# A change to a kernel

A Trainium2 kernel in Tile for eight cores. Each change is traced through the code before it is run; then its result is given, and at the end why.

## The inputs

From the reference program:

~~~python
D_MODEL = 1024
BATCH = 1
SEQ = 256
DEPTH = 2
CONV_DIM = 512
CONV_WIDTH = 31
SB_HEADS = 8
SB_HEAD_DIM = 64
SB_DIM = SB_HEADS * SB_HEAD_DIM
SB_BLOCK = 128
GLA_HEADS = 4
GLA_DK = 128
GLA_DV = 128
GLA_KDIM = GLA_HEADS * GLA_DK
GLA_VDIM = GLA_HEADS * GLA_DV
GLA_GATE_RANK = 16
GLA_GATE_TAU = 16.0
GLA_CHUNK = 64
N_BRANCH = 3
IN_SIZES = (2 * CONV_DIM, 3 * SB_DIM, GLA_KDIM, GLA_KDIM, GLA_VDIM, GLA_VDIM, GLA_GATE_RANK, N_BRANCH * D_MODEL)
IN_COLS = 2 * CONV_DIM + 3 * SB_DIM + 2 * GLA_KDIM + 2 * GLA_VDIM + GLA_GATE_RANK + N_BRANCH * D_MODEL
D_FF = 2816
N_EXPERTS = 8
TOP_K = 2
D_FF_EXPERT = 3584
N_ADA = 6
EPS = 1e-6
kernel_name = 'hybrid_gated_conv_stickbreak_gla_moe'
_drawn_inputs = setup_float32
def setup_float32(seed: int = 0) -> dict:
    key = jax.random.key(0)
    ks = iter(jax.random.split(key, 40))
    def nrm(shape, scale):
        return jax.random.normal(next(ks), shape, jnp.float32) * scale
    def gain(shape):
        return 1.0 + nrm(shape, 0.02)
    L = DEPTH
    ND = (DEPTH + 1) // 2
    NM = DEPTH // 2
    return {
        'x': nrm((BATCH, SEQ, D_MODEL), 1.0),
        'c': nrm((BATCH, D_MODEL), 1.0),
        'ada_w': nrm((L, D_MODEL, N_ADA * D_MODEL), 0.5 * D_MODEL ** -0.5),
        'ada_b': nrm((L, N_ADA * D_MODEL), 0.02),
        'mix_pre_g': gain((L, D_MODEL)),
        'mix_post_g': gain((L, D_MODEL)),
        'ffn_pre_g': gain((L, D_MODEL)),
        'ffn_post_g': gain((L, D_MODEL)),
        'w_in': nrm((L, D_MODEL, IN_COLS), D_MODEL ** -0.5),
        'gla_a2': nrm((L, GLA_GATE_RANK, GLA_KDIM), GLA_GATE_RANK ** -0.5),
        'gla_a_b': nrm((L, GLA_KDIM), 0.02),
        'conv_dw': nrm((L, CONV_WIDTH, CONV_DIM), CONV_WIDTH ** -0.5),
        'conv_dw_b': nrm((L, CONV_DIM), 0.02),
        'conv_ln_g': gain((L, CONV_DIM)),
        'conv_ln_b': nrm((L, CONV_DIM), 0.02),
        'gla_norm_g': gain((L, GLA_VDIM)),
        'w_conv_out': nrm((L, CONV_DIM, D_MODEL), CONV_DIM ** -0.5),
        'w_sb_out': nrm((L, SB_DIM, D_MODEL), SB_DIM ** -0.5),
        'w_gla_out': nrm((L, GLA_VDIM, D_MODEL), GLA_VDIM ** -0.5),
        'w_o': nrm((L, D_MODEL, D_MODEL), D_MODEL ** -0.5),
        'ffn_w_gate': nrm((ND, D_MODEL, D_FF), D_MODEL ** -0.5),
        'ffn_w_up': nrm((ND, D_MODEL, D_FF), D_MODEL ** -0.5),
        'ffn_w_down': nrm((ND, D_FF, D_MODEL), D_FF ** -0.5),
        'router_w': nrm((NM, D_MODEL, N_EXPERTS), D_MODEL ** -0.5),
        'moe_w_gate': nrm((NM, N_EXPERTS, D_MODEL, D_FF_EXPERT), D_MODEL ** -0.5),
        'moe_w_up': nrm((NM, N_EXPERTS, D_MODEL, D_FF_EXPERT), D_MODEL ** -0.5),
        'moe_w_down': nrm((NM, N_EXPERTS, D_FF_EXPERT, D_MODEL), D_FF_EXPERT ** -0.5),
    }
def setup_float32(seed=0):
    import zlib
    import numpy as np
    out = dict(_drawn_inputs(seed))
    spreads = {}
    factors = {'mix_post_g': 2.83,
     'ffn_post_g': 4.062,
     'gla_a_b': 8.0,
     'conv_dw_b': 4.358,
     'conv_ln_g': 3.386,
     'gla_norm_g': 8.0}
    for name, (base, spread) in spreads.items():
        noise = np.random.default_rng([zlib.crc32(name.encode()), seed]).standard_normal(out[name].shape)
        drawn = base * np.exp(spread * noise) if base else spread * noise
        out[name] = __import__('jax').numpy.asarray(drawn.astype(out[name].dtype))
    for name, factor in factors.items():
        out[name] = (out[name] * factor).astype(out[name].dtype)
    return out
def setup_inputs():
    return {k: jnp.asarray(v).astype(jnp.bfloat16) for k, v in setup_float32(0).items()}
~~~

## The kernel

This version passes the check below. Parts that the changes do not touch are left out, as marked.

~~~python
from concourse import mybir
import concourse.bass as bass
F32 = mybir.dt.float32
BF = mybir.dt.bfloat16
H16 = mybir.dt.float16
AF = mybir.ActivationFunctionType
OP = mybir.AluOpType
AXL = mybir.AxisListType
AX = ("core_a", "core_b", "hbm")
HD = ("core_a", "core_b")
G8 = [list(range(8))]
EPS = 1e-6
def input_shard_spec():
    return {
        "ada_w": (None, None, AX),
        "ada_b": (None, AX),
        "gla_a2": (None, None, HD),
        "gla_a_b": (None, HD),
        "conv_dw": (None, None, AX),
        "conv_dw_b": (None, AX),
        "conv_ln_g": (None, AX),
        "conv_ln_b": (None, AX),
# ... lines 23 to 33 left out
    }
def bc_mid(ap, n):
    p, f = ap.shape
    return ap.unsqueeze(1).broadcast_to([p, n, f])
def bc_last(ap, n):
    p, f = ap.shape
    return ap.unsqueeze(2).broadcast_to([p, f, n])
def kernel(tc, ins, outs):
    nc = tc.nc
    V, A, P, PE = nc.vector, nc.scalar, nc.gpsimd, nc.tensor
# ... lines 44 to 48 left out
    wk = wk_cm.__enter__()
# ... lines 50 to 53 left out
    def ps(name, dt=F32, w=512):
        return psp.tile([128, w], dt, name=name, tag="bank")
    def dyn(w, base, width, stride):
        return w[:, bass.ds(pid * stride + base, width)].rearrange("(k p) f -> p k f", p=128)
    phase = [None, []]
    dep = mybir.DependencyInfo(mybir.DependencyClass.NoSync, mybir.DependencyReason.DATA)
    def ACT(o, i, f, **kw):
        r = A.activation(o, i, f, **kw)
        if f in (AF.Exp, AF.Ln, AF.Tanh) and phase[0] is not None:
            tc.add_manual_dep(r.ins, phase[0].ins.name, dep, reason="table phase")
            phase[1].append(r)
        return r
    def set_phase(nm):
        p = A.preload_act_table_set(nm)
        for r in phase[1]:
            tc.add_manual_dep(p.ins, r.ins.name, dep, reason="table phase")
        phase[0], phase[1] = p, []
    def sigmoid(o, x):
        V.tensor_scalar_max(o, x, -80.0)
        ACT(o, o, AF.Exp, scale=-1.0)
        ACT(o, o, AF.Ln, bias=1.0)
        ACT(o, o, AF.Exp, scale=-1.0)
    def sig_mul(o, e, x):
        V.tensor_scalar_add(e, e, 1.0)
        V.reciprocal(e, e)
        V.tensor_tensor(o, x, e, OP.mult)
    def rsqrt(o, i, eps, scale=1.0):
        ACT(o, i, AF.Ln, bias=eps, scale=scale)
        ACT(o, o, AF.Exp, scale=-0.5)
    set_phase("natural_log_exp_and_others")
    epst = cst.tile([128, 3], F32, name="epst")
    for i, v in enumerate((EPS, 1024 * EPS, 128 * EPS)):
        V.memset(epst[:, i:i + 1], v)
    onesf = cst.tile([128, 128], F32, name="onesf")
    V.memset(onesf[:], 1.0)
    negones = cst.tile([128, 128], F32, name="negones")
    V.memset(negones[:], -1.0)
    idf = cst.tile([128, 128], F32, name="idf")
    P.affine_select(out=idf[:], in_=onesf[:], pattern=[[-1, 128]], compare_op=OP.is_equal, fill=0.0, base=0, channel_multiplier=1)
    idb = cst.tile([128, 128], BF, name="idb")
    V.tensor_copy(idb[:], idf[:])
    idh = cst.tile([128, 128], H16, name="idh")
    V.tensor_copy(idh[:], idf[:])
    msk = cst.tile([128, 128], F32, name="msk")
    P.affine_select(out=msk[:], in_=onesf[:], pattern=[[1, 128]], compare_op=OP.is_gt, fill=0.0, base=0, channel_multiplier=-1)
    mneg = cst.tile([128, 128], BF, name="mneg")
    V.tensor_scalar(mneg[:], msk[:], 30000.0, -30000.0, OP.mult, OP.add)
    nu = cst.tile([128, 128], F32, name="nu")
    P.affine_select(out=nu[:], in_=negones[:], pattern=[[-1, 128]], compare_op=OP.is_ge, fill=0.0, base=0, channel_multiplier=1)
    nuh = cst.tile([128, 128], H16, name="nuh")
    V.tensor_copy(nuh[:], nu[:])
    noh = cst.tile([128, 128], H16, name="noh")
    V.memset(noh[:], -1.0)
    mg = cst.tile([128, 128], F32, name="mg")
    P.affine_select(out=mg[:], in_=onesf[:], pattern=[[1, 128]], compare_op=OP.is_ge, fill=0.0, base=0, channel_multiplier=-1)
    P.memset(mg[0:64, 64:128], 0.0)
    smk = cst.tile([128, 256], F32, name="smk")
    V.memset(smk[:], 1.0)
    V.memset(smk[:].rearrange("p (n c) -> p n c", n=4)[:, :, 0:1], 0.0)
    sel = cst.tile([128, 2], F32, name="sel")
# ... lines 114 to 116 left out
    sel8 = cst.tile([128, 8, 2], F32, name="sel8")
    V.tensor_copy(sel8[:], bc_mid(sel[:], 8))
    pst = ps("selt_ps")
    PE.transpose(pst[0:16, 0:128], sel8[:].rearrange("p r h -> p (r h)"), idf[:])
    selt = cst.tile([16, 128], F32, name="selt")
    V.tensor_copy(selt[:], pst[0:16, 0:128])
    ioi = cst.tile([128, 129], mybir.dt.int32, name="ioi")
    P.iota(ioi[:, 0:128], pattern=[[1, 128]], base=1, channel_multiplier=0)
    P.iota(ioi[:, 128:129], pattern=[[0, 1]], base=1, channel_multiplier=1)
    iof = cst.tile([128, 2, 128], H16, name="iof")
    V.tensor_copy(iof[:, 0, :], ioi[:, 0:128])
    V.tensor_scalar_add(iof[:, 1, :], iof[:, 0, :], 128.0)
    iop = cst.tile([128, 2], F32, name="iop")
    V.tensor_copy(iop[:, 0:1], ioi[:, 128:129])
    V.tensor_scalar_add(iop[:, 1:2], iop[:, 0:1], 128.0)
    selE = cst.tile([8, 8, 128], H16, name="selE")
    V.tensor_copy(selE[:], bc_last(idf[0:8, 0:8], 128))
    rowsA = cst.tile([20, 128], BF, name="rowsA")
    nc.sync.dma_start(out=rowsA[0:8, :], in_=ins["c"].rearrange("o (k p) -> (o k) p", p=128))
    nc.scalar.dma_start(out=rowsA[8:20, :], in_=ins["ada_b"].rearrange("l (k p) -> (l k) p", p=128))
    xt = wk.tile([128, 2, 1024], BF, name="xt", tag="pt")
    for j in range(2):
        nc.sync.dma_start(out=xt[:, j, :], in_=ins["x"][0, 128 * j:128 * j + 128, :])
    rows = cst.tile([64, 128], BF, name="rows")
    for i, n in enumerate(["mix_pre_g", "mix_post_g", "ffn_pre_g", "ffn_post_g"]):
        P.dma_start(out=rows[16 * i:16 * i + 16, :], in_=ins[n].rearrange("l (k p) -> (l k) p", p=128))
    rows2 = cst.tile([72, 128], BF, name="rows2")
    P.dma_start(out=rows2[0:62, 0:64], in_=ins["conv_dw"].rearrange("l j c -> (l j) c"))
    for i, n in enumerate(["conv_dw_b", "conv_ln_g", "conv_ln_b", "gla_norm_g"]):
        P.dma_start(out=rows2[62 + 2 * i:64 + 2 * i, 0:64], in_=ins[n][:, :])
    rows3 = cst.tile([2, 128], BF, name="rows3")
    P.dma_start(out=rows3[:], in_=ins["gla_a_b"][:, :])
    a2b = cst.tile([16, 2, 128], BF, name="a2b")
    P.dma_start(out=a2b[:], in_=ins["gla_a2"].rearrange("l r c -> r l c"))
    xo = wk.tile([32, 1024], BF, name="xo", tag="pr")
    nc.scalar.dma_start(out=xo[:], in_=ins["x"][0][bass.ds(pid * 32, 32), :])
    rwb = cst.tile([128, 8, 8], BF, name="rwb")
    adaw = [None, None]
    flight = []
    sync_dep = mybir.DependencyInfo(mybir.DependencyClass.Sync, mybir.DependencyReason.DATA)
    def LD(out, in_):
        r = nc.sync.dma_start(out=out, in_=in_)
        if phase[0] is not None:
            if len(flight) >= 3:
                tc.add_manual_dep(r.ins, flight[-3].ins.name, sync_dep, reason="few loads in flight")
            flight.append(r)
        return r
    NB = 12416
    def block():
        return wp.tile([128, NB], BF, name="blk", tag="blk", bufs=4)
    def part(b, o, *dims):
        n = 1
        for q in dims:
            n *= q
        v = b[:, o:o + n]
        if len(dims) == 2:
            return v.rearrange("p (a f) -> p a f", a=dims[0])
        return v.rearrange("p (a c f) -> p a c f", a=dims[0], c=dims[1])
    ablk = block()
    def load_ada(l):
        adaw[l] = part(ablk, 6144 * l, 8, 768)
        src = ins["ada_w"][l].rearrange("(k p) f -> p k f", p=128)
        for h in range(2):
            LD(adaw[l][:, 4 * h:4 * h + 4, :], src[:, 4 * h:4 * h + 4, :])
    W = [dict(), dict()]
    def load_mixer(l):
        w = ins["w_in"][l]
        d = W[l]
        hd = pid // 2
        d["b"] = block()
        d["n"] = 0
        def mk(nm, shape):
            n = 1
            for q in shape[1:]:
                n *= q
            d["n"] += n
            return part(d["b"], d["n"] - n, *shape[1:])
        d["mk"] = mk
        d["ag"] = mk("wag", [128, 8, 128])
        LD(d["ag"][:, :, 0:64], dyn(w, 0, 64, 64))
        LD(d["ag"][:, :, 64:128], dyn(w, 512, 64, 64))
        d["lr"] = mk("wlr", [128, 8, 80])
        LD(d["lr"][:, :, 0:64], dyn(w, 4096, 64, 64))
        LD(d["lr"][:, :, 64:80], w[:, 4608:4624].rearrange("(k p) f -> p k f", p=128))
        d["gk"] = mk("wgk", [128, 8, 128])
        LD(d["gk"][:], w[:, bass.ds(hd * 128 + 3072, 128)].rearrange("(k p) f -> p k f", p=128))
        d["gq"] = mk("wgq", [128, 8, 128])
        LD(d["gq"][:], w[:, bass.ds(hd * 128 + 2560, 128)].rearrange("(k p) f -> p k f", p=128))
        d["qk"] = mk("wqk", [128, 8, 128])
        LD(d["qk"][:, :, 0:64], dyn(w, 1024, 64, 64))
        LD(d["qk"][:, :, 64:128], dyn(w, 1536, 64, 64))
        d["v"] = mk("wv", [128, 8, 192])
        LD(d["v"][:, :, 0:64], dyn(w, 2048, 64, 64))
        LD(d["v"][:, :, 64:128], dyn(w, 3584, 64, 64))
        oth = hd * 256 + 64 - pid * 64
        oth = nc.s_assert_within(oth, 0, 448) if False else oth
        LD(d["v"][:, :, 128:192], w[:, bass.ds(nc.snap(oth + 3584, min_val=3584, max_val=4032), 64)].rearrange("(k p) f -> p k f", p=128))
        d["gt"] = mk("wgt", [128, 8, 3, 128])
        for c in range(3):
            LD(d["gt"][:, :, c, :], dyn(w, 4624 + 1024 * c, 128, 128))
    def load_outs(l):
        d = W[l]
        d["co"] = d["mk"]("wco", [128, 8, 128])
        src = ins["w_conv_out"][l].rearrange("(r c) f -> c r f", c=64)
        LD(d["co"][0:64], src)
        LD(d["co"][64:128], src)
        d["sg"] = d["mk"]("wsg", [128, 8, 128])
        LD(d["sg"][0:64], ins["w_sb_out"][l].rearrange("(r c) f -> c r f", c=64))
        LD(d["sg"][64:128], ins["w_gla_out"][l].rearrange("(r c) f -> c r f", c=64))
        d["o"] = d["mk"]("wo", [128, 8, 128])
        LD(d["o"][:], ins["w_o"][l].rearrange("(k p) f -> p k f", p=128))
    def load_ffn():
        d = W[0]
        fb = block()
        for n in ("gate", "up"):
            d[n] = part(fb, 2816 * (n == "up"), 8, 352)
            LD(d[n][:], ins["ffn_w_" + n][0].rearrange("(k p) f -> p k f", p=128))
        d["down"] = part(fb, 5632, 3, 1024)
        wd = ins["ffn_w_down"][0]
        LD(d["down"][:, 0:2, :], wd[0:256].rearrange("(k p) f -> p k f", p=128))
        LD(d["down"][0:96, 2, :], wd[256:352])
    MOE = []
    def load_moe(e):
        b = block()
        gu = part(b, 0, 8, 896)
        dn = part(b, 7168, 4, 1024)
        sg = ins["moe_w_gate"][0, e].rearrange("(k p) f -> p k f", p=128)
        su = ins["moe_w_up"][0, e].rearrange("(k p) f -> p k f", p=128)
        for h in range(2):
            ks = slice(4 * h, 4 * h + 4)
            LD(gu[:, ks, 0:448], sg[:, ks, :])
            LD(gu[:, ks, 448:512], su[:, ks, 384:448])
            LD(gu[:, ks, 512:896], su[:, ks, 0:384])
        wd = ins["moe_w_down"][0, e]
        LD(dn[:, 0:3, :], wd[0:384].rearrange("(k p) f -> p k f", p=128))
        LD(dn[0:64, 3, :], wd[384:448])
        return gu, dn
    load_ada(0)
    load_mixer(0)
    load_outs(0)
    load_ada(1)
    load_ffn()
    nc.sync.dma_start(out=rwb[:], in_=ins["router_w"][0].rearrange("(k p) e -> p k e", p=128))
    load_mixer(1)
    load_outs(1)
    for e in range(8):
        MOE.append(load_moe(e))
    vec = cst.tile([128, 84], F32, name="vec")
    prt = ps("rowsA_ps", BF, 128)
# ... lines 266 to 268 left out
    ce = cst.tile([128, 8], F32, name="ce")
    ACT(ce[:], cT, AF.Exp, scale=-1.0)
    cond = cst.tile([128, 8], F32, name="cond")
    sig_mul(cond[:], ce[:], cT)
    chl = cst.tile([128, 8, 2], H16, name="chl")
    V.tensor_copy(chl[:, :, 0], cond[:])
    V.tensor_tensor(chl[:, :, 1], cond[:], chl[:, :, 0], OP.subtract)
    prt1 = ps("rows_ps", BF, 128)
    PE.transpose(prt1[:, 0:64], rows[:], idb[0:64, 0:64])
    V.tensor_copy(vec[:, 0:64], prt1[:, 0:64])
    def gather(ev, mine, pattern, kind="repeat"):
        with tc.collective(replica_groups=G8, shared_outs=[ev], sems=1) as cc:
            (r,) = cc.sems
            inc = cc.remote_dma_broadcast_einops(ev, mine, remote_sem=r, **{kind: pattern})
            cc.wait_inc(r, inc, acquire=[ev])
    a2f = cst.tile([16, 2, 128], F32, name="a2f")
    def late_vectors():
        def after(r):
            tc.add_manual_dep(r.ins, ADA0[0].ins.name, dep, reason="behind the first ada")
# ... lines 288 to 292 left out
        vec2 = cst.tile([128, 72], F32, name="vec2")
        V.tensor_copy(vec2[:], prt2[:, 0:72])
        nvec2 = cst.tile([128, 72], F32, name="nvec2")
        V.tensor_scalar_mul(nvec2[:], vec2[:], -1.0)
        gng = cst.tile([128, 2], F32, name="gng")
        V.tensor_scalar_mul(gng[:], vec2[:, 68:70], float(128 ** 0.5))
        return vec2, nvec2, gng
    ADA0 = []
    MOD = [None, None]
    def ada(l):
# ... lines 303 to 306 left out
        m0 = wk.tile([128, 6], F32, name=f"m0_{l}")
        V.reduce_sum(m0[:], pm[:, 0:12].rearrange("p (j t) -> p j t", t=2), axis=AXL.X)
        ADA0.append(V.tensor_add(m0[:], m0[:], vec[:, 72 + 6 * l:78 + 6 * l]))
        mod = cst.tile([128, 8, 6], F32, name=f"mod{l}")
        gather(mod[:], m0[:], "R p f -> S p R f")
# ... lines 312 to 316 left out
        for nm, sc, gi in (("am", 8, 0), ("af", 32, 2)):
            t = cst.tile([128, 8], F32, name=f"{nm}{l}")
            V.scalar_tensor_tensor(t[:], m[:, sc:sc + 8], 1.0, g(gi), OP.add, OP.mult)
            d[nm] = t[:]
            t2 = cst.tile([128, 8], F32, name=f"{nm}x{l}")
            V.tensor_scalar_mul(t2[:], t[:], 32.0)
            d[nm + "32"] = t2[:]
        for nm, sc, gi in (("gm", 16, 1), ("gf", 40, 3)):
            t = cst.tile([128, 8], F32, name=f"{nm}{l}")
            V.scalar_tensor_tensor(t[:], m[:, sc:sc + 8], 32.0, g(gi), OP.mult, OP.mult)
            d[nm] = t[:]
        MOD[l] = d
    ss = wk.tile([128, 2], F32, name="ss")
    xn = wk.tile([128, 2, 1024], F32, name="xn", tag="big")
    for j in range(2):
        ACT(xn[:, j, :], xt[:, j, :], AF.Square, accum_out=ss[:, j:j + 1])
    rs0 = wk.tile([128, 2], F32, name="rs0")
    rsqrt(rs0[:], ss[:], epst[:, 0:1], 1.0 / 1024)
    for j in range(2):
        V.tensor_scalar_mul(xn[:, j, :], xt[:, j, :], rs0[:, j:j + 1])
    X = cst.tile([128, 8, 32], F32, name="X")
# ... lines 338 to 342 left out
    hT = wk.tile([128, 8, 8, 32], H16, name="hT", tag="hT", bufs=2)
    for k in range(8):
# ... lines 345 to 347 left out
        for j in range(2):
            PE.transpose(px[:, c0 + 128 * j:c0 + 128 * j + 128], xn[:, j, 128 * k:128 * k + 128], idf[:])
        pv = px[:, c0:c0 + 256].rearrange("p (r t) -> p r t", r=8)
        if k % 2:
            V.tensor_scalar(hT[:, :, k, :], pv, MOD[0]["am"][:, k:k + 1], MOD[0]["shm"][:, k:k + 1], OP.mult, OP.add)
        else:
            ACT(hT[:, :, k, :], pv, AF.Identity, scale=MOD[0]["am"][:, k:k + 1], bias=MOD[0]["shm"][:, k:k + 1])
    vec2, nvec2, gng = late_vectors()
    def sub_norm(y, gp, a32, sh, l, nm, last=False):
        v = wk.tile([128, 4, 8, 32], F32, name="nv", tag="big")
        sr = wk.tile([128, 4, 32], F32, name="sr", tag="sr")
        pn = ps(f"pn_{nm}")
        def total(a, b):
            V.reduce_sum(sr[:, a:b], v[:, a:b].rearrange("p i k t -> p i t k"), axis=AXL.X)
            PE.matmul(pn[:, 32 * a:32 * b], lhsT=onesf[:], rhs=sr[:, a:b].rearrange("p i t -> p (i t)"), start=True, stop=True)
        if not last:
            P.tensor_tensor(v[:, 3], X[:], X[:], OP.mult)
        ACT(v[:, 0], y, AF.Square)
        yg = wk.tile([128, 8, 32], F32, name="yg", tag="t1", bufs=2)
        V.tensor_tensor(yg[:], y, bc_last(gp, 32), OP.mult)
        total(0, 1)
        if not last:
            ACT(v[:, 1], yg[:], AF.Square)
            V.tensor_tensor(v[:, 2], X[:], yg[:], OP.mult)
            total(1, 4)
        rs = wk.tile([128, 32], F32, name="rs", tag="rs", bufs=2)
        rsqrt(rs[:], pn[:, 0:32], epst[:, 1:2])
        V.tensor_tensor(yg[:], yg[:], bc_mid(rs[:], 8), OP.mult)
        if last:
            V.tensor_add(X[:], X[:], yg[:])
            return None
        s2 = wk.tile([128, 32], F32, name="s2", tag="rs2", bufs=2)
        s3 = wk.tile([128, 32], F32, name="s3", tag="rs3", bufs=2)
        V.tensor_tensor(s2[:], pn[:, 32:64], rs[:], OP.mult)
        V.scalar_tensor_tensor(s2[:], pn[:, 64:96], 2.0, s2[:], OP.mult, OP.add)
        V.tensor_tensor(s2[:], s2[:], rs[:], OP.mult)
        V.tensor_tensor(s2[:], s2[:], pn[:, 96:128], OP.add)
        V.tensor_scalar_max(s3[:], s2[:], 0.0)
        rs2 = wk.tile([128, 32], F32, name="rs2", tag="rs", bufs=2)
        rsqrt(rs2[:], s3[:], epst[:, 1:2])
        V.tensor_add(X[:], X[:], yg[:])
        xa = wk.tile([128, 8, 32], F32, name="xa", tag="t1", bufs=2)
        V.tensor_tensor(xa[:], X[:], bc_last(a32, 32), OP.mult)
        V.tensor_tensor(xa[:], xa[:], bc_mid(rs2[:], 8), OP.mult)
        h32 = wk.tile([128, 8, 32], F32, name="h32", tag="h32")
        ho = wk.tile([128, 256], H16, name="ho", tag="ho", bufs=2)
        V.tensor_tensor(ho[:].rearrange("p (k t) -> p k t", k=8), xa[:], bc_last(sh, 32), OP.add)
        if nm == "m1":
            V.tensor_tensor(h32[:], xa[:], bc_last(sh, 32), OP.add)
        return h32, ho
    def gather_h(hp):
        ho = hp[1]
        hh = wk.tile([128, 8, 8, 32], H16, name="hT", tag="hT", bufs=2)
        gather(hh[:].rearrange("p r k t -> p r (k t)"), ho[:], "R p f -> S p R f")
        return hh
    def mixer(l, hT):
        d = W[l]
        def proj(name, wt, M):
            pt = ps(name)
            pv = pt[0:M, 0:256].rearrange("p (r t) -> p r t", r=8)
            for k in range(8):
                PE.matmul(pv, lhsT=wt[:, k, :], rhs=hT[:, :, k, :], start=(k == 0), stop=(k == 7))
            return pt
        def wt(nm, shape, dt=F32, bufs=1):
            n = 1
            for q in shape[1:]:
                n *= q
            sh = {"hc": "pt", "me": "pr"}.get(nm)
            if sh:
                return wk.tile(shape, dt, name=nm, tag=sh)
            if dt == F32 and n <= 256:
                return wk.tile(shape, dt, name=nm, tag="t1k", bufs=14)
            return wk.tile(shape, dt, name=nm, tag=nm, bufs=bufs)
        plr = proj(f"plr{l}", d["lr"], 80)
        glr = wt("glr", [16, 256])
        A.copy(glr[:], plr[64:80, 0:256])
        pag = proj(f"pag{l}", d["ag"], 128)
        eg = wt("eg", [64, 256])
        sigmoid(eg[:], pag[64:128, 0:256])
        pa = ps(f"pa{l}")
        PE.matmul(pa[:, 0:256], lhsT=a2f[:, l, :], rhs=glr[:], start=True, stop=True)
        gb = vec2[:, 70 + l:71 + l]
        gs = wt("gs", [128, 256])
        V.tensor_scalar(gs[:], pa[:, 0:256], gb, 0.0, OP.add, OP.min)
        Y = wt("Y", [128, 158], H16)
        V.memset(Y[0:64, 0:30], 0.0)
        V.tensor_tensor(Y[0:64, 30:158], eg[:, 0:128], pag[0:64, 0:128], OP.mult)
        V.tensor_tensor(Y[64:128, 0:158], eg[:, 98:256], pag[0:64, 98:256], OP.mult)
        gab = wt("gab", [128, 256])
        ACT(gab[:], pa[:, 0:256], AF.Abs, bias=gb)
        ACT(gab[:], gab[:], AF.Exp, scale=-1.0)
        ACT(gab[:], gab[:], AF.Ln, bias=1.0)
        V.tensor_tensor(gs[:], gs[:], gab[:], OP.subtract)
        b16 = wt("b16", [128, 256])
        V.tensor_tensor_scan(b16[:], smk[:], gs[:], 0.0, OP.mult, OP.add)
        ebp = wt("ebp", [128, 256])
        ACT(ebp[:], b16[:], AF.Exp, scale=1.0 / 16)
        ebn = wt("ebn", [128, 256])
        ACT(ebn[:], b16[:], AF.Exp, scale=-1.0 / 16)
        pqk = proj(f"pqk{l}", d["qk"], 128)
        qT = wt("qT", [64, 256], H16)
        A.mul(qT[:], pqk[0:64, 0:256], 0.125)
        kT = wt("kT", [64, 256], H16)
        V.tensor_copy(kT[:], pqk[64:128, 0:256])
        pc = ps(f"pc{l}")
        for j in range(31):
            PE.matmul(pc[:, 0:128], lhsT=DG[l][:, j, :], rhs=Y[:, j:j + 128], start=(j == 0), stop=(j == 30))
        c1 = wt("c1", [128, 2, 128])
        cb = vec2[:, 62 + l:63 + l]
        ACT(c1[:, 0, :], pc[:, 0:128], AF.Identity, bias=cb)
        ACT(c1[:, 1, :], pc[:, 0:128], AF.Square, bias=cb)
        pst = ps(f"pst{l}")
        PE.matmul(pst[0:2, 0:256], lhsT=sel[:], rhs=c1[:].rearrange("p a t -> p (a t)"), start=True, stop=True)
        st = wt("st", [2, 256])
        V.tensor_copy(st[:], pst[0:2, 0:256])
        ste = wt("ste", [16, 256])
        gather(ste[:], st[:], "R p f -> S (R p) f")
        pgk = proj(f"pgk{l}", d["gk"], 128)
        ki = wt("ki", [128, 256])
        V.tensor_tensor(ki[:], pgk[:, 0:256], ebn[:], OP.mult)
        pgq = proj(f"pgq{l}", d["gq"], 128)
        qd = wt("qd", [128, 256])
        V.scalar_tensor_tensor(qd[:], pgq[:, 0:256], float(128 ** -0.5), ebp[:], OP.mult, OP.mult)
        ke = wt("ke", [128, 4, 64])
        dec = ebp[:].rearrange("p (n c) -> p n c", n=4)[:, :, 63]
        V.tensor_tensor(ke[:], ki[:].rearrange("p (n c) -> p n c", n=4), bc_last(dec, 64), OP.mult)
        hc = wt("hc", [128, 8, 256], H16)
        for j in range(2):
            P.tensor_copy(hc[:, :, 128 * j:128 * j + 128].rearrange("p k (r t) -> p k r t", r=4), hT[:, 4 * j:4 * j + 4].rearrange("p r k t -> p k r t"))
        pvv = ps(f"pvv{l}")
        for j in range(2):
            for k in range(8):
                PE.matmul(pvv[:, 192 * j:192 * j + 192], lhsT=hc[:, k, 128 * j:128 * j + 128], rhs=d["v"][:, k, :], start=(k == 0), stop=(k == 7))
        vs = wt("vs", [128, 2, 192])
        A.copy(vs[:], pvv[:, 0:384].rearrange("p (j f) -> p j f", j=2))
        vsb = wt("vsb", [128, 2, 64], H16)
        V.tensor_copy(vsb[:], pvv[:, 0:384].rearrange("p (j f) -> p j f", j=2)[:, :, 0:64])
        pz = ps(f"pz{l}")
        def zz(dst, stop):
            PE.matmul(dst[:, 0:256], lhsT=kT[:, 0:128], rhs=qT[:], start=True, stop=stop)
        zz(pz, True)
        PE.matmul(pz[:, 256:384], lhsT=kT[:, 128:256], rhs=qT[:, 128:256], start=True, stop=True)
        za = wt("za", [128, 384])
        ACT(za[:], pz[:, 0:384], AF.Abs)
        ACT(za[:], za[:], AF.Exp, scale=-1.0)
        ACT(za[:], za[:], AF.Ln, bias=1.0)
        nl = wt("nl", [128, 3, 128], H16)
        nlf = nl[:].rearrange("p a t -> p (a t)")
        V.scalar_tensor_tensor(nlf, pz[:, 0:384], 0.0, za[:], OP.max, OP.add)
        for a in (0, 2):
            V.tensor_tensor(nl[:, a, :], nl[:, a, :], msk[:], OP.mult)
        pp = ps(f"pp{l}")
        zz(pp, False)
        PE.matmul(pp[:, 0:128], lhsT=idb[:], rhs=mneg[:], start=False, stop=False)
        PE.matmul(pp[:, 0:256], lhsT=nuh[:], rhs=nlf[:, 0:256], start=False, stop=False)
        PE.matmul(pp[:, 128:256], lhsT=noh[:], rhs=nlf[:, 256:384], start=False, stop=True)
        pp2 = ps(f"pp2{l}")
        PE.matmul(pp2[:, 0:128], lhsT=kT[:, 128:256], rhs=qT[:, 128:256], start=True, stop=False)
        PE.matmul(pp2[:, 0:128], lhsT=idb[:], rhs=mneg[:], start=False, stop=False)
        PE.matmul(pp2[:, 0:128], lhsT=nuh[:], rhs=nlf[:, 256:384], start=False, stop=True)
        att = wt("att", [128, 384], H16)
        ACT(att[:, 0:256], pp[:, 0:256], AF.Exp)
        ACT(att[:, 256:384], pp2[:, 0:128], AF.Exp)
        pay = wt("pay", [128, 384], H16)
        pso = ps(f"pso{l}")
        PE.matmul(pso[0:64, 0:256], lhsT=vsb[:, 0, :], rhs=att[:, 0:256], start=True, stop=False)
        PE.matmul(pso[0:64, 128:256], lhsT=vsb[:, 1, :], rhs=att[:, 256:384], start=False, stop=True)
        A.copy(pay[0:64, 0:256], pso[0:64, 0:256])
        psc = ps(f"psc{l}")
        for j in range(2):
            PE.matmul(psc[:, 128 * j:128 * j + 128], lhsT=ki[:, 128 * j:128 * j + 128], rhs=qd[:, 128 * j:128 * j + 128], start=True, stop=True)
        sc = wt("sc", [128, 2, 128])
        V.tensor_tensor(sc[:], psc[:, 0:256].rearrange("p (j c) -> p j c", j=2), bc_mid(mg[:], 2), OP.mult)
        pkt = ps(f"pkt{l}")
        kef = ke[:].rearrange("p n c -> p (n c)")
        PE.transpose(pkt[:, 0:128], kef[:, 0:128], idf[:])
        PE.transpose(pkt[0:64, 128:256], kef[:, 128:192], idf[:])
        ket = wt("ket", [128, 2, 128])
        A.copy(ket[:, 0, :], pkt[:, 0:128])
        A.copy(ket[0:64, 1, :], pkt[0:64, 128:256])
        S = []
        for n in range(3):
            pds = ps(f"pds{l}{n}")
            p0 = 64 * (n % 2)
            PE.matmul(pds[:, 0:128], lhsT=ket[p0:p0 + 64, n // 2, :], rhs=vs[p0:p0 + 64, n // 2, 64:192], start=True, stop=True)
            s = wt(f"S{n}", [128, 128])
            if n == 0:
                V.tensor_copy(s[:], pds[:, 0:128])
            else:
                V.scalar_tensor_tensor(s[:], S[-1][:], ebp[:, 64 * n + 63:64 * n + 64], pds[:, 0:128], OP.mult, OP.add)
            S.append(s)
        po = ps(f"po{l}")
        for j in range(2):
            PE.matmul(po[:, 128 * j:128 * j + 128], lhsT=vs[:, j, 64:192], rhs=sc[:, j, :], start=True, stop=False)
            for n in (2 * j, 2 * j + 1):
                if n:
                    PE.matmul(po[:, 64 * n:64 * n + 64], lhsT=S[n - 1][:], rhs=qd[:, 64 * n:64 * n + 64], start=False, stop=(n % 2 == 1))
        ge = wt("ge", [64, 256])
        sigmoid(ge[:], plr[0:64, 0:256])
        sgg = wt("sgg", [64, 256])
        V.tensor_tensor(sgg[:], ge[:], plr[0:64, 0:256], OP.mult)
        osq = wt("osq", [128, 256])
        ACT(osq[:], po[:, 0:256], AF.Square)
        pon = ps(f"pon{l}")
        PE.matmul(pon[0:64, 0:256], lhsT=onesf[:, 0:64], rhs=osq[:], start=True, stop=True)
        ors = wt("ors", [64, 256])
        rsqrt(ors[:], pon[0:64, 0:256], epst[0:64, 2:3])
        V.tensor_tensor(ors[:], ors[:], sgg[:], OP.mult)
        V.scalar_tensor_tensor(pay[64:128, 0:256], po[0:64, 0:256], gng[0:64, l:l + 1], ors[:], OP.mult, OP.mult)
        pb = ps(f"pb{l}")
        PE.matmul(pb[:, 0:256], lhsT=selt[:], rhs=ste[:], start=True, stop=True)
        dd = wt("dd", [128, 128])
        V.scalar_tensor_tensor(dd[:], pb[:, 0:128], -1.0 / 512, c1[:, 0, :], OP.mult, OP.add)
        msq = wt("msq", [128, 128])
        ACT(msq[:], pb[:, 0:128], AF.Square, scale=1.0 / 512)
        V.scalar_tensor_tensor(msq[:], pb[:, 128:256], 1.0 / 512, msq[:], OP.mult, OP.subtract)
        V.tensor_scalar_max(msq[:], msq[:], 0.0)
        rsqrt(msq[:], msq[:], epst[:, 0:1])
        V.tensor_tensor(dd[:], dd[:], msq[:], OP.mult)
        le = wt("le", [128, 128])
        ACT(le[:], dd[:], AF.Exp, scale=nvec2[:, 64 + l:65 + l], bias=nvec2[:, 66 + l:67 + l])
        V.tensor_scalar(dd[:], dd[:], vec2[:, 64 + l:65 + l], vec2[:, 66 + l:67 + l], OP.mult, OP.add)
        sig_mul(pay[:, 256:384], le[:], dd[:])
        ev = wk.tile([128, 8, 384], H16, name="ev", tag="ev")
        gather(ev[:], pay[:], "R p f -> S p R f")
        set_phase("exp_and_others")
        eg3 = wt("eg3", [128, 3, 256])
        for c in range(3):
            pg = ps(f"pg{l}{c}")
            pv = pg[:, 0:256].rearrange("p (r t) -> p r t", r=8)
            for k in range(8):
                PE.matmul(pv, lhsT=d["gt"][:, k, c, :], rhs=hT[:, :, k, :], start=(k == 0), stop=(k == 7))
            ACT(eg3[:, c, :], pg[:, 0:256], AF.Tanh, scale=0.5)
        set_phase("natural_log_exp_and_others")
        pyb, pyg, pc0, pc1 = ps(f"pyb{l}"), ps(f"pyg{l}"), ps(f"pc0{l}"), ps(f"pc1{l}")
# ... lines 583 to 590 left out
        mb = wt("mb", [128, 256])
        V.scalar_tensor_tensor(mb[:], eg3[:, 1, :], 1.0, pyb[:, 0:256], OP.add, OP.mult)
        mc = wt("mc", [128, 256])
        V.scalar_tensor_tensor(mc[:], eg3[:, 2, :], 1.0, pyg[:, 0:256], OP.add, OP.mult)
        V.tensor_add(mb[:], mb[:], mc[:])
        ma = wt("ma", [128, 256])
        V.scalar_tensor_tensor(ma[:, 0:128], eg3[:, 0, 0:128], 1.0, pc0[:, 0:128], OP.add, OP.mult)
        V.scalar_tensor_tensor(ma[:, 128:256], eg3[:, 0, 128:256], 1.0, pc1[:, 0:128], OP.add, OP.mult)
        m16 = wt("m16", [128, 256], H16)
        V.tensor_add(m16[:], mb[:], ma[:])
        me = wt("me", [128, 8, 256], H16)
        gather(me[:], m16[:], "R p f -> S p R f")
        py = ps(f"py{l}")
# ... lines 604 to 608 left out
        gather(ye[:], yo[:], "R p S f -> S p R f", kind="rearrange")
        return ye
    def evac(pt, banks):
        for k in range(8):
            src = banks[k // 2][:, 256 * (k % 2):256 * (k % 2) + 256].rearrange("p (s t) -> p s t", s=8)
            if k % 2:
                V.tensor_scalar_mul(pt[:, :, k, :], src, 0.5)
            else:
                A.mul(pt[:, :, k, :], src, 0.5)
    def exchange(pt, nm):
        pr = wk.tile([128, 8, 256], H16, name="pr", tag="pr", bufs=1)
        gather(pr[:], pt[:].rearrange("p s k t -> p s (k t)"), "R p S f -> S p R f", kind="rearrange")
        acc = ps(f"acc_{nm}")
        for r in range(8):
            PE.matmul(acc[:, 0:256], lhsT=idh[:], rhs=pr[:, r, :], start=(r == 0), stop=(r == 7))
        return acc[:, 0:256].rearrange("p (k t) -> p k t", k=8)
    def ffn(hT):
        d = W[0]
        set_phase("exp_and_others")
        act = wk.tile([128, 3, 256], H16, name="act", tag="hs", bufs=2)
        for i, M in enumerate((128, 128, 96)):
# ... lines 630 to 634 left out
            e = wk.tile([128, 256], F32, name="fe", tag="th", bufs=2)
            ACT(e[0:M], pg[0:M, 0:256], AF.Tanh, scale=0.5)
            V.scalar_tensor_tensor(e[0:M], e[0:M], 1.0, pg[0:M, 0:256], OP.add, OP.mult)
            V.tensor_tensor(act[0:M, i, :], e[0:M], pu[0:M, 0:256], OP.mult)
        banks = [ps(f"fd{b}") for b in range(4)]
# ... lines 640 to 643 left out
        pt = wk.tile([128, 8, 8, 32], H16, name="pt", tag="pt", bufs=1)
# ... lines 645 to 647 left out
    def route(h32, ho):
        hv = ho[:].rearrange("p (k t) -> p k t", k=8)
        hl = wk.tile([128, 8, 32], H16, name="hl")
# ... lines 651 to 656 left out
        lg = wk.tile([32, 8], F32, name="lg")
        V.tensor_copy(lg[:], pl[0:32, 0:8])
        mx = wk.tile([32, 8], F32, name="mx")
        V.max(mx[:], lg[:])
        ex = wk.tile([32, 9], F32, name="ex")
        nm1 = wk.tile([32, 1], F32, name="nm1")
# ... lines 663 to 667 left out
        cmb = wk.tile([32, 8], F32, name="cmb")
# ... lines 669 to 672 left out
        ct = wk.tile([8, 32], F32, name="ct")
        V.tensor_copy(ct[:], pct[0:8, 0:32])
        call = wk.tile([8, 8, 32], F32, name="call")
        gather(call[:], ct[:], "R p f -> S p R f")
        return call
    def token_rows(ho):
        hr = wk.tile([32, 1024], H16, name="hr", tag="fo")
# ... lines 680 to 684 left out
        htok = wk.tile([128, 2, 1024], H16, name="htok", tag="hT", bufs=2)
# ... lines 686 to 692 left out
    def moe(h32, ho):
# ... lines 694 to 697 left out
        mk_ = wk.tile([8, 256], F32, name="mk_")
        V.tensor_single_scalar(mk_[:], callf, 0.0, op=OP.is_gt)
        cum = wk.tile([8, 256], F32, name="cum")
        V.tensor_tensor_scan(cum[:], onesf[0:8, 0:1].broadcast_to([8, 256]), mk_[:], 0.0, OP.mult, OP.add)
        posp = wk.tile([8, 2, 8, 16], F32, name="posp")
# ... lines 703 to 709 left out
        posT = wk.tile([128, 16], F32, name="posT")
        V.tensor_copy(posT[:], pt_[:, 0:16])
        pc16 = wk.tile([8, 512], H16, name="pc16")
        P.tensor_tensor(pc16[:, 0:256], cum[:], mk_[:], OP.mult)
        P.tensor_copy(pc16[:, 256:512], callf)
        ov = wk.tile([8, 1], F32, name="ov")
# ... lines 716 to 718 left out
        ovi = wk.tile([1, 1], mybir.dt.int32, name="ovi")
        V.tensor_copy(ovi[:], pov[0:1, 0:1])
        G = wk.tile([128, 2, 8, 128], H16, name="G", tag="ev")
        Sc = wk.tile([128, 8, 256], H16, name="Sc", tag="hT", bufs=2)
        ys = wk.tile([128, 8, 1024], H16, name="ys", tag="big")
        def make_G(e, b):
            for j in range(2):
                V.tensor_scalar(G[:, j, e, :], iof[:, b, :], posT[:, 8 * j + e:8 * j + e + 1], None, OP.is_equal)
        def make_S(e, b):
            pb = ps(f"pcb{e}")
            PE.matmul(pb[:, 0:512], lhsT=selE[:, e, :], rhs=pc16[:], start=True, stop=True)
            sb_ = wk.tile([128, 512], H16, name="sb_", tag="sb_")
            A.copy(sb_[:], pb[:, 0:512])
            V.scalar_tensor_tensor(Sc[:, e, :], sb_[:, 0:256], iop[:, b:b + 1], sb_[:, 256:512], OP.is_equal, OP.mult)
        def pick(e):
            hs = wk.tile([128, 8, 128], H16, name="hs", tag="hs", bufs=2)
# ... lines 735 to 746 left out
        def expert(e, gu, dn, hs, nxt):
# ... lines 748 to 752 left out
            th = wk.tile([128, 512], F32, name="th", tag="th", bufs=2)
            ACT(th[:], pg[:], AF.Tanh, scale=0.5)
            V.scalar_tensor_tensor(th[:], th[:], 1.0, pg[:], OP.add, OP.mult)
            act = wk.tile([128, 4, 128], H16, name="mact", tag="mact", bufs=2)
# ... lines 757 to 759 left out
            for h in range(2):
                py = ps(f"my{e}{h}")
                for i in range(4):
                    M = 128 if i < 3 else 64
# ... lines 764 to 770 left out
        def scatter():
            banks = [ps(f"md{b}") for b in range(4)]
            for m in range(8):
                dst = banks[m // 2][:, 256 * (m % 2):256 * (m % 2) + 256]
                for e in range(8):
                    PE.matmul(dst, lhsT=ys[:, e, 128 * m:128 * m + 128], rhs=Sc[:, e, :], start=(e == 0), stop=(e == 7))
            return banks
# ... lines 778 to 780 left out
            def nxt(e=e):
                make_S(e, 0)
                if e < 7:
                    make_G(e + 1, 0)
                    return pick(e + 1)
            hs = expert(e, MOE[e][0], MOE[e][1], hs, nxt)
        pt = wk.tile([128, 8, 8, 32], H16, name="pt", tag="pt", bufs=1)
# ... lines 788 to 804 left out
    DG = []
    def build_dg(l):
        dg = cst.tile([128, 31, 128], BF, name="dg", tag="dg")
        for j in range(0, 31, 4):
            n = min(4, 31 - j)
            P.tensor_tensor(dg[:, j:j + n, :], bc_mid(idf[:], n), bc_last(vec2[:, 31 * l + j:31 * l + j + n], 128), OP.mult)
        DG.append(dg)
# ... lines 812 to 824 left out
    fo = wk.tile([32, 1024], BF, name="fo", tag="fo")
# ... lines 826 to 830 left out
    fe = wk.tile([32, 8, 1024], BF, name="fe_", tag="big")
# ... lines 832 to 836 left out
~~~

## The check

Each version is built for the chip and then run in the instruction-level simulator with its race detector on. The run must end, and the outputs must be finite and agree with the reference within bounds. A version can fail by a data race, a semaphore race, a deadlock, NaN or inf, wrong values, a read of memory that it has not written, or a refusal by the build. The simulator fills memory that was never written with NaN and refuses most reads of bytes that still belong to an earlier tile. Tile gives a tile its slot at its first write; tiles of one tag take their slots in the order in which the code first writes them, while other ready work may be reordered; a deadlock over slots is found when the kernel is built.

## Change 1, to the kernel above

~~~diff
--- before.py
+++ after.py
@@ -152,13 +152,13 @@
     nc.scalar.dma_start(out=xo[:], in_=ins["x"][0][bass.ds(pid * 32, 32), :])
     rwb = cst.tile([128, 8, 8], BF, name="rwb")
     adaw = [None, None]
-    flight = []
+    flight, depth = [], [6]
     sync_dep = mybir.DependencyInfo(mybir.DependencyClass.Sync, mybir.DependencyReason.DATA)
     def LD(out, in_):
         r = nc.sync.dma_start(out=out, in_=in_)
         if phase[0] is not None:
-            if len(flight) >= 3:
-                tc.add_manual_dep(r.ins, flight[-3].ins.name, sync_dep, reason="few loads in flight")
+            if len(flight) >= depth[0]:
+                tc.add_manual_dep(r.ins, flight[-depth[0]].ins.name, sync_dep, reason="few loads in flight")
             flight.append(r)
         return r
     NB = 12416
@@ -253,6 +253,7 @@
         return gu, dn
     load_ada(0)
     load_mixer(0)
+    depth[0] = 2
     load_outs(0)
     load_ada(1)
     load_ffn()
@@ -356,35 +357,40 @@
     def sub_norm(y, gp, a32, sh, l, nm, last=False):
         v = wk.tile([128, 4, 8, 32], F32, name="nv", tag="big")
         sr = wk.tile([128, 4, 32], F32, name="sr", tag="sr")
-        pn = ps(f"pn_{nm}")
         def total(a, b):
+            pn = ps(f"pn{a}_{nm}")
             V.reduce_sum(sr[:, a:b], v[:, a:b].rearrange("p i k t -> p i t k"), axis=AXL.X)
-            PE.matmul(pn[:, 32 * a:32 * b], lhsT=onesf[:], rhs=sr[:, a:b].rearrange("p i t -> p (i t)"), start=True, stop=True)
+            PE.matmul(pn[:, 0:32 * (b - a)], lhsT=onesf[:], rhs=sr[:, a:b].rearrange("p i t -> p (i t)"), start=True, stop=True)
+            return pn
         if not last:
             P.tensor_tensor(v[:, 3], X[:], X[:], OP.mult)
+            pX = total(3, 4)
+            sX = wk.tile([128, 32], F32, name="sX", tag="sX")
+            A.copy(sX[:], pX[:, 0:32])
         ACT(v[:, 0], y, AF.Square)
         yg = wk.tile([128, 8, 32], F32, name="yg", tag="t1", bufs=2)
         V.tensor_tensor(yg[:], y, bc_last(gp, 32), OP.mult)
-        total(0, 1)
+        pn = total(0, 1)
         if not last:
             ACT(v[:, 1], yg[:], AF.Square)
-            V.tensor_tensor(v[:, 2], X[:], yg[:], OP.mult)
-            total(1, 4)
+            V.scalar_tensor_tensor(v[:, 2], X[:], 2.0, yg[:], OP.mult, OP.mult)
+            pn2 = total(1, 3)
         rs = wk.tile([128, 32], F32, name="rs", tag="rs", bufs=2)
         rsqrt(rs[:], pn[:, 0:32], epst[:, 1:2])
-        V.tensor_tensor(yg[:], yg[:], bc_mid(rs[:], 8), OP.mult)
         if last:
+            V.tensor_tensor(yg[:], yg[:], bc_mid(rs[:], 8), OP.mult)
             V.tensor_add(X[:], X[:], yg[:])
             return None
         s2 = wk.tile([128, 32], F32, name="s2", tag="rs2", bufs=2)
         s3 = wk.tile([128, 32], F32, name="s3", tag="rs3", bufs=2)
-        V.tensor_tensor(s2[:], pn[:, 32:64], rs[:], OP.mult)
-        V.scalar_tensor_tensor(s2[:], pn[:, 64:96], 2.0, s2[:], OP.mult, OP.add)
+        V.tensor_tensor(s2[:], pn2[:, 0:32], rs[:], OP.mult)
+        V.tensor_tensor(s2[:], s2[:], pn2[:, 32:64], OP.add)
         V.tensor_tensor(s2[:], s2[:], rs[:], OP.mult)
-        V.tensor_tensor(s2[:], s2[:], pn[:, 96:128], OP.add)
+        V.tensor_tensor(s2[:], s2[:], sX[:], OP.add)
         V.tensor_scalar_max(s3[:], s2[:], 0.0)
         rs2 = wk.tile([128, 32], F32, name="rs2", tag="rs", bufs=2)
         rsqrt(rs2[:], s3[:], epst[:, 1:2])
+        V.tensor_tensor(yg[:], yg[:], bc_mid(rs[:], 8), OP.mult)
         V.tensor_add(X[:], X[:], yg[:])
         xa = wk.tile([128, 8, 32], F32, name="xa", tag="t1", bufs=2)
         V.tensor_tensor(xa[:], X[:], bc_last(a32, 32), OP.mult)
@@ -444,6 +450,10 @@
         ACT(ebp[:], b16[:], AF.Exp, scale=1.0 / 16)
         ebn = wt("ebn", [128, 256])
         ACT(ebn[:], b16[:], AF.Exp, scale=-1.0 / 16)
+        ge = wt("ge", [64, 256])
+        sigmoid(ge[:], plr[0:64, 0:256])
+        sgg = wt("sgg", [64, 256])
+        V.tensor_tensor(sgg[:], ge[:], plr[0:64, 0:256], OP.mult)
         pqk = proj(f"pqk{l}", d["qk"], 128)
         qT = wt("qT", [64, 256], H16)
         A.mul(qT[:], pqk[0:64, 0:256], 0.125)
@@ -482,6 +492,19 @@
         A.copy(vs[:], pvv[:, 0:384].rearrange("p (j f) -> p j f", j=2))
         vsb = wt("vsb", [128, 2, 64], H16)
         V.tensor_copy(vsb[:], pvv[:, 0:384].rearrange("p (j f) -> p j f", j=2)[:, :, 0:64])
+        pay = wt("pay", [128, 384], H16)
+        psc = ps(f"psc{l}")
+        for j in range(2):
+            PE.matmul(psc[:, 128 * j:128 * j + 128], lhsT=ki[:, 128 * j:128 * j + 128], rhs=qd[:, 128 * j:128 * j + 128], start=True, stop=True)
+        sc = wt("sc", [128, 2, 128])
+        V.tensor_tensor(sc[:], psc[:, 0:256].rearrange("p (j c) -> p j c", j=2), bc_mid(mg[:], 2), OP.mult)
+        pkt = ps(f"pkt{l}")
+        kef = ke[:].rearrange("p n c -> p (n c)")
+        PE.transpose(pkt[:, 0:128], kef[:, 0:128], idf[:])
+        PE.transpose(pkt[0:64, 128:256], kef[:, 128:192], idf[:])
+        ket = wt("ket", [128, 2, 128])
+        A.copy(ket[:, 0, :], pkt[:, 0:128])
+        A.copy(ket[0:64, 1, :], pkt[0:64, 128:256])
         pz = ps(f"pz{l}")
         def zz(dst, stop):
             PE.matmul(dst[:, 0:256], lhsT=kT[:, 0:128], rhs=qT[:], start=True, stop=stop)
@@ -496,6 +519,32 @@
         V.scalar_tensor_tensor(nlf, pz[:, 0:384], 0.0, za[:], OP.max, OP.add)
         for a in (0, 2):
             V.tensor_tensor(nl[:, a, :], nl[:, a, :], msk[:], OP.mult)
+        pb = ps(f"pb{l}")
+        PE.matmul(pb[:, 0:256], lhsT=selt[:], rhs=ste[:], start=True, stop=True)
+        dd = wt("dd", [128, 128])
+        V.scalar_tensor_tensor(dd[:], pb[:, 0:128], -1.0 / 512, c1[:, 0, :], OP.mult, OP.add)
+        msq = wt("msq", [128, 128])
+        ACT(msq[:], pb[:, 0:128], AF.Square, scale=1.0 / 512)
+        V.scalar_tensor_tensor(msq[:], pb[:, 128:256], 1.0 / 512, msq[:], OP.mult, OP.subtract)
+        V.tensor_scalar_max(msq[:], msq[:], 0.0)
+        rsqrt(msq[:], msq[:], epst[:, 0:1])
+        V.tensor_tensor(dd[:], dd[:], msq[:], OP.mult)
+        le = wt("le", [128, 128])
+        V.tensor_scalar(dd[:], dd[:], vec2[:, 64 + l:65 + l], vec2[:, 66 + l:67 + l], OP.mult, OP.add)
+        sigmoid(le[:], dd[:])
+        V.tensor_tensor(pay[:, 256:384], le[:], dd[:], OP.mult)
+        S = []
+        pds = ps(f"pds{l}")
+        for n in range(3):
+            p0 = 64 * (n % 2)
+            PE.matmul(pds[:, 128 * n:128 * n + 128], lhsT=ket[p0:p0 + 64, n // 2, :], rhs=vs[p0:p0 + 64, n // 2, 64:192], start=True, stop=True)
+        for n in range(3):
+            s = wt(f"S{n}", [128, 128])
+            if n == 0:
+                V.tensor_copy(s[:], pds[:, 0:128])
+            else:
+                V.scalar_tensor_tensor(s[:], S[-1][:], ebp[:, 64 * n + 63:64 * n + 64], pds[:, 128 * n:128 * n + 128], OP.mult, OP.add)
+            S.append(s)
         pp = ps(f"pp{l}")
         zz(pp, False)
         PE.matmul(pp[:, 0:128], lhsT=idb[:], rhs=mneg[:], start=False, stop=False)
@@ -508,44 +557,16 @@
         att = wt("att", [128, 384], H16)
         ACT(att[:, 0:256], pp[:, 0:256], AF.Exp)
         ACT(att[:, 256:384], pp2[:, 0:128], AF.Exp)
-        pay = wt("pay", [128, 384], H16)
         pso = ps(f"pso{l}")
         PE.matmul(pso[0:64, 0:256], lhsT=vsb[:, 0, :], rhs=att[:, 0:256], start=True, stop=False)
         PE.matmul(pso[0:64, 128:256], lhsT=vsb[:, 1, :], rhs=att[:, 256:384], start=False, stop=True)
         A.copy(pay[0:64, 0:256], pso[0:64, 0:256])
-        psc = ps(f"psc{l}")
-        for j in range(2):
-            PE.matmul(psc[:, 128 * j:128 * j + 128], lhsT=ki[:, 128 * j:128 * j + 128], rhs=qd[:, 128 * j:128 * j + 128], start=True, stop=True)
-        sc = wt("sc", [128, 2, 128])
-        V.tensor_tensor(sc[:], psc[:, 0:256].rearrange("p (j c) -> p j c", j=2), bc_mid(mg[:], 2), OP.mult)
-        pkt = ps(f"pkt{l}")
-        kef = ke[:].rearrange("p n c -> p (n c)")
-        PE.transpose(pkt[:, 0:128], kef[:, 0:128], idf[:])
-        PE.transpose(pkt[0:64, 128:256], kef[:, 128:192], idf[:])
-        ket = wt("ket", [128, 2, 128])
-        A.copy(ket[:, 0, :], pkt[:, 0:128])
-        A.copy(ket[0:64, 1, :], pkt[0:64, 128:256])
-        S = []
-        for n in range(3):
-            pds = ps(f"pds{l}{n}")
-            p0 = 64 * (n % 2)
-            PE.matmul(pds[:, 0:128], lhsT=ket[p0:p0 + 64, n // 2, :], rhs=vs[p0:p0 + 64, n // 2, 64:192], start=True, stop=True)
-            s = wt(f"S{n}", [128, 128])
-            if n == 0:
-                V.tensor_copy(s[:], pds[:, 0:128])
-            else:
-                V.scalar_tensor_tensor(s[:], S[-1][:], ebp[:, 64 * n + 63:64 * n + 64], pds[:, 0:128], OP.mult, OP.add)
-            S.append(s)
         po = ps(f"po{l}")
         for j in range(2):
             PE.matmul(po[:, 128 * j:128 * j + 128], lhsT=vs[:, j, 64:192], rhs=sc[:, j, :], start=True, stop=False)
             for n in (2 * j, 2 * j + 1):
                 if n:
                     PE.matmul(po[:, 64 * n:64 * n + 64], lhsT=S[n - 1][:], rhs=qd[:, 64 * n:64 * n + 64], start=False, stop=(n % 2 == 1))
-        ge = wt("ge", [64, 256])
-        sigmoid(ge[:], plr[0:64, 0:256])
-        sgg = wt("sgg", [64, 256])
-        V.tensor_tensor(sgg[:], ge[:], plr[0:64, 0:256], OP.mult)
         osq = wt("osq", [128, 256])
         ACT(osq[:], po[:, 0:256], AF.Square)
         pon = ps(f"pon{l}")
@@ -554,20 +575,6 @@
         rsqrt(ors[:], pon[0:64, 0:256], epst[0:64, 2:3])
         V.tensor_tensor(ors[:], ors[:], sgg[:], OP.mult)
         V.scalar_tensor_tensor(pay[64:128, 0:256], po[0:64, 0:256], gng[0:64, l:l + 1], ors[:], OP.mult, OP.mult)
-        pb = ps(f"pb{l}")
-        PE.matmul(pb[:, 0:256], lhsT=selt[:], rhs=ste[:], start=True, stop=True)
-        dd = wt("dd", [128, 128])
-        V.scalar_tensor_tensor(dd[:], pb[:, 0:128], -1.0 / 512, c1[:, 0, :], OP.mult, OP.add)
-        msq = wt("msq", [128, 128])
-        ACT(msq[:], pb[:, 0:128], AF.Square, scale=1.0 / 512)
-        V.scalar_tensor_tensor(msq[:], pb[:, 128:256], 1.0 / 512, msq[:], OP.mult, OP.subtract)
-        V.tensor_scalar_max(msq[:], msq[:], 0.0)
-        rsqrt(msq[:], msq[:], epst[:, 0:1])
-        V.tensor_tensor(dd[:], dd[:], msq[:], OP.mult)
-        le = wt("le", [128, 128])
-        ACT(le[:], dd[:], AF.Exp, scale=nvec2[:, 64 + l:65 + l], bias=nvec2[:, 66 + l:67 + l])
-        V.tensor_scalar(dd[:], dd[:], vec2[:, 64 + l:65 + l], vec2[:, 66 + l:67 + l], OP.mult, OP.add)
-        sig_mul(pay[:, 256:384], le[:], dd[:])
         ev = wk.tile([128, 8, 384], H16, name="ev", tag="ev")
         gather(ev[:], pay[:], "R p f -> S p R f")
         set_phase("exp_and_others")
~~~

### Trace

1. The hunks in order.
- `LD`: the constant 3 becomes `depth[0]`, 6 at first, then 2 after `load_mixer(0)`. It touches only manual dependencies.
- `sub_norm`: one PSUM tile `pn` becomes up to three (`pX`, `pn`, `pn2`), tag "bank". It adds `sX`, a new tag in `wk`. The doubling moves into `v[:, 2]`, and the `yg` scaling moves later.
- `mixer`, after `ebn`: `ge` and `sgg` move up (tag "t1k").
- `mixer`, after `vsb`: `pay`, `psc`, `sc`, `pkt`, `ket` move up.
- `mixer`, after `nl`: `pb`, `dd`, `msq`, `le` move up, with `sigmoid` in place of `sig_mul`. The `S` loop moves up and its three tiles `pds{l}{n}` become one `pds{l}` with columns 128n to 128n+127.
- The old copies are deleted.

2. Can `LD` wait on itself or on a later load? The first six calls see `len(flight)` 0 to 5 and add nothing. The seventh depends on `flight[-6]`, the first. `load_ada(0)` makes 2 calls, and `load_mixer(0)` makes 2+2+1+1+2+3+3 = 14, so 16 loads are listed before `depth[0] = 2`. The seventeenth depends on `flight[-2]`, the fifteenth. Every edge points backward and has class Sync, so no cycle starts here, and the block slots are as before.

3. Does `sub_norm` still compute the same sum? `pX` holds the sum of X² in columns 0:32, and `sX` copies it with the ScalarE, which may read PSUM. `pn` holds the sum of y². `total(1, 3)` writes 64 columns of `pn2`: the sum of yg², then the sum of 2·X·yg. Then s2 = (pn2[0:32]·rs + pn2[32:64])·rs + sX, which is the squared norm of X + rs·yg. Squares and products read `yg` before its scaling, which now stands just before `V.tensor_add(X[:], X[:], yg[:])`. With `last`, the scaling sits in the branch. The values agree.

4. Is each slice of `sr` and `v` written before it is read? `total(3, 4)` reads `v[:, 3]`, written by GpSimd from SBUF. `total(0, 1)` follows the Square into `v[:, 0]`, and `total(1, 3)` follows writes to 1 and 2. Each vector instruction there takes at most one PSUM tensor: `pn2[:, 32:64]` with `s2`, for instance. The three matmuls use K = 128 and separate banks, and `sX` adds 128 bytes per partition. Nothing fails.

5. Can the "t1k" ring of 14 slots close a cycle? The new order is glr, eg, gs, gab, b16, ebp, ebn, ge, sgg, c1, st, ste, ki, qd, then ke as the fifteenth. ke needs one release: glr is done after `pa`, which needs nothing later. At sc and ket the tiles held for later work are ebp, sgg, c1, ste, ki, qd, ke and sc itself, eight at most. At S2 they are ebp, sgg, qd, sc, S0, S1 plus ket, dd and le at worst, nine. At osq, fewer remain. Every other holder has readers that need no later tile. It closes below 14.

6. Does the bank order stall? `plr` is now read for the last time at `sgg`, earlier than before, so one bank is freed sooner. `pb` needs `ste`, whose gather needs only `st`, produced from `pst` before it. `pds` needs `ket` and `vs`, both already written. No tile waits for a later one in the moved code.

7. Is the conv branch still right? `dd` is normalised, then scaled and biased by `vec2`, then `sigmoid(le[:], dd[:])` clamps at -80 and applies Exp, Ln, Exp, all within the natural-log phase. The product dd·sigmoid(dd) goes to `pay[:, 256:384]`. Exp of 80 is about 5.5e34, finite in fp32. The former form used `nvec2` for the negated affine; the result is equal. `pay` is written in its three regions (0:64 × 0:256, 64:128 × 0:256, all × 256:384) before the gather, save nothing unwritten.

8. Are the new `pds` writes legal together? The lines are `p0 = 64 * (n % 2)` and `PE.matmul(pds[:, 128 * n:128 * n + 128], lhsT=ket[p0:p0 + 64, n // 2, :], rhs=vs[p0:p0 + 64, n // 2, 64:192], start=True, stop=True)`.
- n = 0: operands on partitions 0-63, row tile 0, output columns 0:128.
- n = 1: operands on partitions 64-127, row tile 64, output columns 128:256.
- n = 2: operands on partitions 0-63, row tile 0, output columns 256:384.

All three write partitions 0-127 of one 2 KiB bank. 384 fp32 columns take 1536 bytes, so the space fits. `start=True` clears only bits, and no group here accumulates further, so finished data survives.

9. What orders n = 0 against n = 1? They are adjacent on the TensorE with no reader between, and the loop that evacuates comes afterwards. Between two TensorE instructions there is queue order only. The Trainium skill's TensorE page says matmuls on different row groups run concurrently, starting about 4 ns apart. Its PSUM page says different row tiles may not access the same PSUM bank at the same time, that software must synchronise them, and that such writes into one bank × quadrant raise the collision even at disjoint columns. Starts and ends in program order do not prevent overlap. The same holds between n = 1 and n = 2.

10. Did the earlier code have this overlap? It called `ps(f"pds{l}{n}")` per n, so the two row tiles wrote different banks. Elsewhere in `mixer`, `psc`, `pkt` and `po` use operands on all 128 partitions: `kef[:, 128:192]` is [128, 64], so its transpose is K = 128. `pso` likewise. `pb` has K = 16 and one matmul. Only `pds` mixes row tiles within a bank.

11. Weighing. Loads, normalisation, slots and the conv branch hold. The merged `pds` puts row tiles 0 and 64 into one bank, back to back, with no semaphore, in both layers and on every core. Nothing in the code between n = 0 and n = 1 separates them. The forecast is a PSUM bank conflict reported as a data race in layer 0, at the second `pds` matmul.

Verdict before the run: it fails with a data race (chance of passing: 10 in 100).

### Result

The version failed with a data race.

~~~text
concourse.bass_interp.WorkerRaceCondition: Worker process crashed during simulation: 1 (exit code 1), 2 (exit code 1), 3 (exit code 1), 4 (exit code 1), 8 (exit code 1)
Worker 1 raised bass_rust.PsumBankConflict: PSUM bank conflict (core 0): PE WRITE(pds0_797) and the earlier PE WRITE(pds0_797) both use PSUM bank 3, partitions 0-31, and nothing orders them: the earlier instruction is PE instruction #323 and engine PE is only synchronized with PE instructions through #317. PSUM collision: two Tensor Engine matmuls from different row tiles (stationary operands at SBUF partitions 0 and 64, tiling mode 64x128) write the same PSUM bank quadrant (partitions 0-127 and 0-127) without ordering. The PE array runs different row tiles of one tiling mode concurrently; on  [cut]
Prior Instruction I-798 :  PE Matmult wait:S[Activation_88]>=26 out=[dt.float32@pds0_797_set:[[512, 128], [1, 128]]] in=[dt.float32@vs_752_set+64:[[384, 64], [1, 128]], dt.float32@ket_765_set:[[256, 64], [1, 128]]] start_tensor_calc=True stop_tensor_calc=True tile_size=(64, 128) tile_position=(0, 0)  layer=timed_kernel
Current Instruction I-799 :  PE Matmult out=[dt.float32@pds0_797_set+128:[[512, 128], [1, 128]]] in=[dt.float32@vs_752_set+24640:[[384, 64], [1, 128]], dt.float32@ket_765_set+16384:[[256, 64], [1, 128]]] start_tensor_calc=True stop_tensor_calc=True tile_size=(64, 128) tile_position=(64, 0)  update:S[PE_88]+=2 layer=timed_kernel
Prior Instruction Traceback:
File "kernel.py", line 820, in kernel
y = mixer(0, hT)
File "kernel.py", line 540, in mixer
PE.matmul(pds[:, 128 * n:128 * n + 128], lhsT=ket[p0:p0 + 64, n // 2, :], rhs=vs[p0:p0 + 64, n // 2, 64:192], start=True, stop=True)
~~~

## Trying a fix

Step 9 found it: I-798 is n = 0 at `tile_position=(0, 0)`, and I-799 is n = 1 at `(64, 0)`, both writing `pds0_797` in bank 3; #323 lies beyond the synchronized #317. Row tiles 0 and 64 need separate banks; n = 0 and n = 2 may share one.

~~~diff
--- before.py
+++ after.py
@@ -535,14 +535,16 @@
         V.tensor_tensor(pay[:, 256:384], le[:], dd[:], OP.mult)
         S = []
-        pds = ps(f"pds{l}")
+        pds = [ps(f"pds{l}{b}") for b in range(2)]
         for n in range(3):
             p0 = 64 * (n % 2)
-            PE.matmul(pds[:, 128 * n:128 * n + 128], lhsT=ket[p0:p0 + 64, n // 2, :], rhs=vs[p0:p0 + 64, n // 2, 64:192], start=True, stop=True)
+            c0 = 128 * (n // 2)
+            PE.matmul(pds[n % 2][:, c0:c0 + 128], lhsT=ket[p0:p0 + 64, n // 2, :], rhs=vs[p0:p0 + 64, n // 2, 64:192], start=True, stop=True)
         for n in range(3):
             s = wt(f"S{n}", [128, 128])
             if n == 0:
-                V.tensor_copy(s[:], pds[:, 0:128])
+                V.tensor_copy(s[:], pds[0][:, 0:128])
             else:
-                V.scalar_tensor_tensor(s[:], S[-1][:], ebp[:, 64 * n + 63:64 * n + 64], pds[:, 128 * n:128 * n + 128], OP.mult, OP.add)
+                c0 = 128 * (n // 2)
+                V.scalar_tensor_tensor(s[:], S[-1][:], ebp[:, 64 * n + 63:64 * n + 64], pds[n % 2][:, c0:c0 + 128], OP.mult, OP.add)
             S.append(s)
         pp = ps(f"pp{l}")
~~~

Row tile 0 now writes only `pds[0]`, in columns 0:128 and 128:256, and row tile 64 only `pds[1]`. Two live tiles hold different banks. The second start in `pds[0]` clears bits, not the finished data. One more bank is held into the S loop, but its readers need no later PSUM tile. The original used three such tiles. The remaining risk is a second fault that the stopped simulation did not reach. Chance of passing: 88 in 100.

The patched version passed the check.

The pass confirms that giving row tile 64 its own bank removes the reported conflict; the patched version was not run on a chip. The patch cures the fault: n = 0 and n = 2 share `pds[0]` and a row tile, where queue order is enough. Separate banks are one cure, not the only one: a semaphore wait between matmuls of different row tiles would also meet the rule. The patch gives up the merge into a single bank and keeps the rest of the change. The printed lines show no second place to mend.

## Why change 1 failed

The Trainium skill's PSUM page gives the rule: different row tiles may not access one bank at the same time, and software must order them; queue order does not. One tile per n, `ps(f"pds{l}{n}")`, kept these writes in separate banks before the change. A chip would be exposed too: the page measured error 1004 at four or more fp32 columns per matmul, and these write 128.

The trace in hindsight. Steps 8 and 9 decided it, and step 10 rightly gives the earlier separate tiles as the protection. Step 6 is incomplete: "`plr` is now read for the last time at `sgg`, earlier than before" is true, but "No tile waits for a later one" ignores that `pX`, `pn` and `pn2` also take banks, and that outside the moved code `po` is read for the last time with `ors`, which needs the later `pon`. Step 5's fifteenth tile, ke, recounts correctly, but its peak counts were not run through in full. Step 7's "the result is equal" is too strong: Exp of -Ln(1 + e) replaces the reciprocal of 1 + e, and the input is now clamped at -80, so the two forms agree only up to small errors, which the check's bounds allow. The patched version keeps the other hunks, so their values and slots pass the check together, though no run tested one alone. Step 11's "at the second `pds` matmul", in layer 0, matches the message. Step 9 credits the PSUM page with too much in one clause: the page states "disjoint columns" for pairs of different engines, not for two TensorE writes; here it is the message, with the current write at `pds0_797_set+128`, that shows it.

To carry over. When outputs of several matmuls are merged into one PSUM bank, check the start partition of each one's operands: different row tiles of one tiling mode that write the same bank quadrant, issued without ordering, need separate banks or an ordering between them, even at disjoint columns.
